# Hybrid mLSTM and differential-attention layer with a routed mixture of experts

A Trainium2 kernel in Tile, and a series of changes to it. Each change is traced through the code, then its result is given.

The kernel takes 256 tokens and 256 context tokens through a modulated norm, an mLSTM branch and a differential-attention branch, a gated merge, an output projection, a router with 32 experts and a final norm. Most projection weights stream over the sync queue into the four-slot `ring`; each `Chunk` splits them into two F32R parts and accumulates three matmuls per block in `acc` banks. Between chunk steps `work.tick()` advances generators for the modulation, gates and attention, and `need` ticks until a named generator has ended. Experts run in pairs with one-hot gather and scatter matmuls over 64 rows each, and a conditional loop serves experts with more rows. The framework derives waits from the recorded accesses of each tile, and a tile gets a slot of its tag at its first write, once an earlier tile has released one.

## The inputs

The reference program's inputs, by name, type and shape:

~~~text
x: float32 [1, 256, 1024]
c: float32 [1, 1024]
ctx: float32 [1, 256, 1024]
c_ctx: float32 [1024]
ada_w: float32 [1, 1024, 6144]
ada_b: float32 [1, 6144]
norm1_g: float32 [1, 1024]
norm2_g: float32 [1, 1024]
w_in: float32 [1, 1024, 8208]
mlstm_gate_b: float32 [1, 16]
mlstm_norm_g: float32 [1, 4, 256]
diff_lambda: float32 [1, 4, 64]
diff_norm_g: float32 [1, 8, 128]
w_branch_a: float32 [1, 1024, 1024]
w_branch_b: float32 [1, 1024, 1024]
w_out: float32 [1, 1024, 1024]
router_w: float32 [1, 1024, 32]
router_b: float32 [1, 32]
exp_w1: float32 [1, 32, 1024, 2048]
exp_b1: float32 [1, 32, 2048]
exp_w2: float32 [1, 32, 1024, 1024]
exp_b2: float32 [1, 32, 1024]
final_norm_g: float32 [1024]
~~~

## The kernel

This version passes the check below. Parts that the changes do not touch are left out, as marked.

~~~python
from contextlib import ExitStack
import numpy as np
import concourse.bass as bass
import concourse.tile as tile
from concourse import mybir
from concourse.bass import ds
from concourse._compat import with_exitstack
F32 = mybir.dt.float32
F32R = mybir.dt.float32r
BF16 = mybir.dt.bfloat16
I32 = mybir.dt.int32
AF = mybir.ActivationFunctionType
OP = mybir.AluOpType
AX = mybir.AxisListType
PSUM = bass.MemoryType.PSUM
DRAM = bass.MemoryType.DRAM
D = 1024
KT = D // 128
T = 256
CTX = 256
E = 32
CAP = 64
EPS = 1e-6
LAM_INIT = 0.2
NEG = -1.0e30
R1, R2, LOOK = 4, 14, 2
PER_M, PER_D = 5, 5
FAR = 4096.0
ORDER = (1, 2, 3, 12, 0, 0, 0, 0, 5, 6, 10, 7, 4, 11, 8, 9, 13, 14)
C_MQ, C_MK, C_MV, C_G, C_O, C_DQ, C_DK, C_DV, C_P8, C_P9 = (
    0, 512, 1024, 2048, 2064, 3088, 4112, 5136, 6160, 7184)
K_ID, K_TRI, K_IOTA, K_FOLD = 0, 128, 256, 320
K_N = 352
F_MF, F_MB, F_COS, F_SIN = 0, 256, 512, 768
F_N = 1024
SWAP16 = [(i + 16) % 32 for i in range(32)]
def const_blocks():
# ... lines 38 to 48 left out
    t = np.arange(T)
    inv = np.float32(10000.0) ** (-np.arange(16, dtype=np.float32) / np.float32(16))
    row = (t // 64).astype(np.float32)
    col = (t % 64).astype(np.float32)
# ... lines 53 to 58 left out
    def __init__(self):
        self.live = []
    def add(self, gen):
        self.live.append(gen)
        return gen
    def tick(self):
        for g in list(self.live):
            if next(g, self) is self:
                self.live.remove(g)
    def finish(self, name, named):
        while name not in named or named[name] in self.live:
            self.tick()
def pipe(units, period):
    units, live, t = list(units), [], 0
    while units or live:
        if units and t % period == 0:
            live.append(units.pop(0))
        for g in list(live):
            if next(g, pipe) is pipe:
                live.remove(g)
        t += 1
        yield
@with_exitstack
def hybrid_layer(ctx: ExitStack, tc, a, out, dbg=None):
# ... lines 83 to 86 left out
    ENG = mybir.EngineType
    ctx.enter_context(tc.manual_schedule())
    def dump(name, ap):
        if dbg and name in dbg:
            nc.gpsimd.dma_start(dbg[name], ap)
    def lanes(ap):
        return ap.bitcast(F32)
    def rsqrt(y, v, t):
# ... lines 95 to 102 left out
    def rstd_of(pool_, ssq, n, shape, name):
        v = pool_.tile(shape, F32, name=name + "v", bufs=1)
        y = pool_.tile(shape, F32, name=name + "y", bufs=1)
        t = pool_.tile(shape, F32, name=name + "t", bufs=1)
        dve.tensor_scalar(v, ssq, 1.0 / n, EPS, op0=OP.mult, op1=OP.add)
        rsqrt(y, v, t)
        return y
    def bcast(dst, src, off=0, n=D):
        nc.gpsimd.dma_start(dst, bass.AP(tensor=src.tensor, offset=src.offset + off, ap=[[0, 128], [1, n]]))
    keep = ctx.enter_context(tc.tile_pool(name="keep", bufs=1))
    ring = ctx.enter_context(tc.tile_pool(name="ring", bufs=R1))
    dram = ctx.enter_context(tc.tile_pool(name="dram", bufs=1, space=DRAM))
    def piece(src_ap, k, n, pool_=None, tile_=None):
        w = tile_ if tile_ is not None else (pool_ or ring).tile([128, 2048], F32, name="w", tag="w")
        v = w[:, 0:k * n].rearrange("p (k n) -> p k n", k=k)
        nc.sync.dma_start(v, src_ap)
        return v
    fr = ExitStack()
    early = ctx.enter_context(tc.tile_pool(name="early", bufs=1))
    four = fr.enter_context(tc.tile_pool(name="four", bufs=3))
    tmp2 = fr.enter_context(tc.tile_pool(name="tmp2", bufs=6))
    big = fr.enter_context(tc.tile_pool(name="big", bufs=9))
    stg = fr.enter_context(tc.tile_pool(name="stg", bufs=3))
    sm = fr.enter_context(tc.tile_pool(name="sm", bufs=1))
    upool = fr.enter_context(tc.tile_pool(name="upool", bufs=1))
    ps_acc = ctx.enter_context(tc.tile_pool(name="ps_acc", bufs=4, space=PSUM))
    ps_s = fr.enter_context(tc.tile_pool(name="ps_s", bufs=1, space=PSUM))
    ps_p = fr.enter_context(tc.tile_pool(name="ps_p", bufs=2, space=PSUM))
    def b8(shape, name, dtype=F32):
        return big.tile(shape, dtype, name=name, tag="b8")
    def f4(shape, name):
        return four.tile(shape, F32, name=name, tag="f4")
    def t2(shape, name):
        return tmp2.tile(shape, F32, name=name, tag="t2")
    def acc():
        return ps_acc.tile([128, 512], F32, name="acc", tag="acc")
    def pp():
        return ps_p.tile([128, 512], F32, name="pp", tag="pp")
    cst = keep.tile([128, K_N], F32, name="cst")
    x1 = keep.tile([128, 2, D], F32, name="x1")
    u2 = keep.tile([128, 2, D], F32, name="u2")
    gate = keep.tile([128, 2, E], F32, name="gate")
    sel = keep.tile([128, 2, E], BF16, name="sel")
    posm = keep.tile([128, 2, E], F32, name="posm")
    cnt = keep.tile([1, 1], I32, name="cnt")
    ones = keep.tile([128, 128], F32, name="ones")
    ident = cst[:, K_ID:K_ID + 128]
    fcst = early.tile([128, F_N], F32, name="fcst", tag="ea")
    cc = sm.tile([128, KT, 2], F32, name="cc")
    nc.sync.dma_start(cc, a["cT"])
    nc.sync.dma_start(cst, a["consts"])
    nc.sync.dma_start(x1, a["x"].rearrange("(m p) d -> p m d", p=128))
    xc = b8([128, 2, D], "xc")
    nc.sync.dma_start(xc, a["ctx"].rearrange("(m p) d -> p m d", p=128))
    small = {}
    def load_small(*names):
        for n in names:
            small[n] = sm.tile(list(a[n].shape), F32, name=n)
            nc.sync.dma_start(small[n], a[n])
    load_small("ng1T", "ada_bT")
    sil = sm.tile([128, KT, 32], F32, name="sil")
    pool.memset(sil, 0.0)
    pool.memset(ones, 1.0)
    trib = sm.tile([128, 128], BF16, name="trib")
    oneb = sm.tile([128, 128], BF16, name="oneb")
    B2T = sm.tile([128, KT], F32, name="B2T")
    th = sm.tile([128, KT, 2], F32, name="th")
# ... lines 170 to 172 left out
    ssq = sm.tile([128, 4], F32, name="ssq1")
# ... lines 174 to 184 left out
    S0 = ps_s.tile([128, 2, 512], F32, name="S", tag="S")
    A1 = sm.tile([128, 2, KT], F32, name="A1")
    B1 = sm.tile([128, 2, KT], F32, name="B1")
# ... lines 188 to 191 left out
    def ada_load(n):
        for _ in range(n):
            if quarters:
                j, h = quarters.pop(0)
                w = ring.tile([128, 2048], F32, name="w", tag="w")
                v = w.rearrange("p (k s n) -> p k s n", k=4, s=2)
                for s in range(2):
                    nc.sync.dma_start(v[:, :, s], a["ada_w"][512 * h:512 * h + 512, 1024 * s + 256 * j:1024 * s + 256 * j + 256]
                                      .rearrange("(k p) n -> p k n", p=128))
                aw[j, h] = v
# ... lines 202 to 218 left out
    uh = upool.tile([128, KT, 512], F32R, name="uh")
    ul = upool.tile([128, KT, 512], F32R, name="ul")
    us, xt = {}, {}
    def xpose(k):
        xt[k] = pp()
        for m in range(4):
            mm(xt[k][:, m * 128:(m + 1) * 128], xm[m][:, k * 128:(k + 1) * 128], dg[m], start=True, stop=True)
    def u_first(k):
        us[k] = t2([128, 512], "u")
        for m, s in ((0, slice(256, 512)), (1, slice(0, 256))):
            if k % 2 == 0:
                dve.tensor_scalar(us[k][:, s], xt[k][:, s], A1[:, m, k:k + 1], B1[:, m, k:k + 1],
                                  op0=OP.mult, op1=OP.add)
            else:
                act.activation(us[k][:, s], xt[k][:, s], AF.Identity, scale=A1[:, m, k:k + 1], bias=B1[:, m, k:k + 1])
    def u_second(k):
        act.copy(uh[:, k], us[k])
        dve.tensor_tensor(out=ul[:, k], in0=us[k], in1=lanes(uh[:, k]), op=OP.subtract)
    work = Work()
    mrow = dram.tile([8, 512], F32, name="mrow")
    def ada_rest():
        for b in (1, 2):
            sums = b8([128, 4, 512], "sums")
            for k in range(KT):
                w = piece(a["ada_w"][k * 128:(k + 1) * 128, 2048 * b:2048 * b + 2048].rearrange("p (k n) -> p k n", k=4),
                          4, 512)
                yield
                for g in range(4):
                    if k == 0:
                        dve.tensor_scalar(sums[:, g], w[:, g], sil[:, k, 0:1], None, op0=OP.mult)
                    else:
                        dve.scalar_tensor_tensor(sums[:, g], w[:, g], sil[:, k, 0:1], sums[:, g], op0=OP.mult, op1=OP.add)
                    yield
            m = t2([128, 512], "adab")
            nc.sync.dma_start(m, bass.AP(tensor=a["ada_b"].tensor, offset=a["ada_b"].offset + 2048 * b,
                                         ap=[[512, 4], [0, 32], [1, 512]]))
            yield
            yield
            ps = pp()
            for g in range(4):
                mm(ps[32 * g:32 * g + 32], ones[:, 0:32], sums[:, g], start=True, stop=True)
            dve.tensor_tensor(out=m, in0=ps, in1=m, op=OP.add)
            nc.gpsimd.dma_start(mrow[4 * b - 4:4 * b], m[0:128:32])
    Gc = sm.tile([128, 4, 64], F32, name="Gc")
    enm = sm.tile([128, 2, 64], F32, name="enm")
    gG = early.tile([64, 512], F32, name="gG", tag="eb")
    gN = early.tile([64, 512], F32, name="gN", tag="ec")
    nlam = sm.tile([128, 1], F32, name="nlam")
    def lam_work():
        lamr = t2([128, 256], "lamr")
        bcast(lamr, a["lam"], n=256)
        yield
        lp = t2([128, 64], "lp")
        le = sm.tile([128, 2], F32, name="le")
        for i in range(2):
            dve.scalar_tensor_tensor(lp, lamr[:, i * 128:i * 128 + 64], 1.0, lamr[:, i * 128 + 64:i * 128 + 128],
                                     op0=OP.mult, op1=OP.mult, accum_out=le[:, i:i + 1])
        act.activation(le, le, AF.Exp)
        dve.scalar_tensor_tensor(nlam, le[:, 1:2], -LAM_INIT, le[:, 0:1], op0=OP.add, op1=OP.subtract)
    def gates_work(pg):
        gf = t2([64, 512], "gf")
        gi = t2([64, 512], "gi")
        for dst, r in ((gf, 0), (gi, 64)):
            act.copy(dst[0:32], pg[r:r + 32])
# ... lines 283 to 292 left out
        dve.scalar_tensor_tensor(gf, gf, 0.0, ge, op0=OP.min, op1=OP.subtract)
        gF = t2([64, 512], "gF")
        dve.tensor_tensor_scan(gF, gf, gf, 0.0, op0=OP.add, op1=OP.min)
        yield
        pool.tensor_tensor(out=gi, in0=gi, in1=gF, op=OP.subtract)
        yield
        gM = t2([64, 512], "gM")
        dve.tensor_tensor_scan(gM, gi, gi, 0.0, op0=OP.max, op1=OP.max)
        yield
        pool.tensor_tensor(out=gF[:, 256:512], in0=gF[:, 256:512], in1=gM[:, 256:512], op=OP.add)
        for r, rv in ((slice(0, 32), 1), (slice(32, 64), -1)):
            for h in range(2):
                pool.tensor_copy(gG[r, h * 256:h * 256 + 256], gi[r, h * 256:h * 256 + 256][:, ::rv])
            pool.tensor_scalar(gN[r, 0:256], gM[r, 256:512][:, ::rv], -1.0, None, op0=OP.mult)
            pool.tensor_copy(gN[r, 256:512], gF[r, 256:512][:, ::rv])
            yield
        for _ in range(4):
            yield
        pt = pp()
        for b in range(4):
            tr(pt[:, b * 64:b * 64 + 64], gG[:, b * 128:b * 128 + 128], ident[0:64, 0:64])
        for b in range(2):
            tr(pt[:, 256 + b * 64:256 + b * 64 + 64], gN[:, 256 + b * 128:256 + b * 128 + 128], ident[0:64, 0:64])
        dve.tensor_copy(Gc, pt[:, 0:256].rearrange("p (b r) -> p b r", b=4))
        act.activation(enm, pt[:, 256:384].rearrange("p (b r) -> p b r", b=2), AF.Exp, scale=-1.0)
    St = {}
    hm_ = []
    dd = sm.tile([128, 2, 8], F32, name="dd")
    def mlstm_unit(h, d):
        if not hm_:
            hm_.append(b8([128, 2, 4, 256], "hm"))
        hm = hm_[0]
        if d == 0:
            St[h] = ps_s.tile([128, 4, 256], F32, name="S", tag="S")
            for b in range(4):
                mm(St[h][:, b], mk[:, h, b * 128:b * 128 + 128], mq[:, h], start=True, stop=True)
        S = St[h]
        r = 32 * d + h
# ... lines 331 to 373 left out
    ssm = sm.tile([128, 2, 4], F32, name="ssm")
    def to_chan(src, gcol, vh, vl, ks):
        for k in ks:
            p = pp()
# ... lines 378 to 398 left out
    sso = sm.tile([128, 2, 8], F32, name="sso")
    def diff_unit(c, h, tt):
        if not od_:
            od_.append(b8([128, 2, 8, 128], "od"))
        od = od_[0]
        dq, dk, dv = dqs[c], dks[c], dvs[c]
        S = ps_s.tile([128, 2, 512], F32, name="S", tag="S")
        for m in range(2):
            mm(S[:, m], dq[64 * m:64 * m + 64, h, tt * 128:tt * 128 + 128], dk[64 * m:64 * m + 64, h],
               start=True, stop=True)
        yield
        mx = sm.tile([128, 8], F32, name="mx", bufs=2)
        dve.tensor_reduce(out=mx[:, 0:2], in_=S, op=OP.max, axis=AX.X)
        dve.tensor_scalar(mx[:, 0:2], mx[:, 0:2], -0.125, None, op0=OP.mult)
        P = [t2([128, 512], "P") for _ in range(2)]
        for m in (1, 0):
            act.activation(P[m], S[:, m], AF.Exp, scale=0.125, bias=mx[:, m:m + 1], accum_out=mx[:, 2 + m:3 + m])
        yield
        yield
        dve.reciprocal(mx[:, 5:6], mx[:, 3:4])
        dve.tensor_tensor(out=mx[:, 5:6], in0=mx[:, 5:6], in1=nlam, op=OP.mult)
        dve.tensor_scalar(P[1], P[1], mx[:, 5:6], None, op0=OP.mult)
        dve.reciprocal(mx[:, 4:5], mx[:, 2:3])
        dve.scalar_tensor_tensor(P[0], P[0], mx[:, 4:5], P[1], op0=OP.mult, op1=OP.add)
        yield
        yield
        yield
        pa = pp()
        for b in range(4):
            tr(pa[:, b * 128:b * 128 + 128], P[0][:, b * 128:b * 128 + 128], ident)
        aT = t2([128, 512], "aT")
        act.copy(aT, pa)
        yield
        yield
        po = pp()
        for b in range(4):
            mm(po[:, 0:128], aT[:, b * 128:b * 128 + 128], dv[:, b, h * 128:h * 128 + 128],
               start=(b == 0), stop=(b == 3))
        yield
        hh = 4 * c + h
        dve.tensor_copy(od[:, tt, hh], po[:, 0:128])
        j = t2([128, 128], "junk3")
        act.activation(j, po[:, 0:128], AF.Square, accum_out=sso[:, tt, hh:hh + 1])
    def diff_post(c):
        od = od_[0]
        rso = rstd_of(sm, sso[:, :, 4 * c:4 * c + 4], 128, [128, 2, 4], "rso%d" % c)
        yield
        dve.tensor_tensor(out=od[:, :, 4 * c:4 * c + 4], in0=od[:, :, 4 * c:4 * c + 4],
                          in1=rso[:, :, :, None].to_broadcast([128, 2, 4, 128]), op=OP.mult)
        yield
        if c == 0:
            br["bh"] = b8([128, KT, 256], "bh", F32R)
            br["bl"] = b8([128, KT, 256], "bl", F32R)
        yield from to_chan(lambda tt, k: od[:, tt, k], dng8, br["bh"], br["bl"], range(4 * c, 4 * c + 4))
    ALLT, LAT = (0, 512), (256, 512)
    w_in = a["w_in"]
    class Chunk:
        def __init__(self, src, c0, kind, toks, evac, u=None, done=None, before=None, width=512, tail=None,
                     later=None, place=None):
            self.place = place
            self.ws = {}
            self.src, self.c0, self.kind, self.toks, self.evac = src, c0, kind, toks, evac
            self.u = u or (lambda: (uh, ul))
            self.done, self.before, self.width, self.tail, self.later = done, before, width, tail, later
            self.st = {}
            self.n = (toks[1] - toks[0]) // 128 if kind == "tok" else width // 128
            self.half = kind == "chan" and toks[1] - toks[0] == 256
            self.ticks = 1 if width < 512 else self.n * (2 if toks[1] - toks[0] == 512 and kind == "chan" else
                                                         2 if kind == "tok" else 1) // 4
        def load(self, i):
            self.ws[i] = piece(self.src[i * 512:i * 512 + 512, self.c0:self.c0 + 512]
                               .rearrange("(k p) n -> p k n", p=128), 4, 512,
                               tile_=self.place(i) if self.place else None)
        def split(self, k):
            n = self.width
            if n < 512:
                if k == 0:
                    self.w = piece(self.src, KT, n)
                raw = self.w[:, k]
            else:
                if k % 4 == 0 and k // 4 not in self.ws:
                    self.load(k // 4)
                raw = self.ws[k // 4][:, k % 4]
            wh = stg.tile([128, 512], F32R, name="wh")
            wl = stg.tile([128, 512], F32R, name="wl")
# ... lines 484 to 486 left out
        def step(self, k):
            if k == 0:
                self.ps = [acc() for _ in range(self.n // 2 if self.half else self.n)]
            vh, vl = self.u()
            wh, wl = self.st.pop(k)
            st, sp = k == 0, k == KT - 1 and self.tail is None
            t0, t1 = self.toks
            for j in range(self.n):
                if self.kind == "tok":
                    s = slice(t0 + j * 128, t0 + j * 128 + 128)
                    mm(self.ps[j], vh[:, k, s], wh, start=st, stop=False)
                    mm(self.ps[j], vh[:, k, s], wl, start=False, stop=False)
                    mm(self.ps[j], vl[:, k, s], wh, start=False, stop=sp)
                else:
                    c = slice(j * 128, j * 128 + 128)
                    if self.half:
                        o, f, g = self.ps[j // 2][:, j % 2 * 256:j % 2 * 256 + 256], st and j % 2 == 0, True
                    else:
                        o, f, g = self.ps[j], st, False
                    mm(o, wh[:, c], vh[:, k, t0:t1], start=f, stop=False, skip_group_check=g)
                    mm(o, wh[:, c], vl[:, k, t0:t1], start=False, stop=False, skip_group_check=g)
                    mm(o, wl[:, c], vh[:, k, t0:t1], start=False, stop=sp, skip_group_check=g)
            if k == KT - 1:
                if self.tail:
                    self.tail(self.ps)
                for j, p in enumerate(self.ps):
                    self.evac(j, p)
                if self.later:
                    work.add(self.later(self.ps))
                if self.done:
                    self.done()
    chunks = []
    def add(*args, **kw):
        chunks.append(Chunk(*args, **kw))
    named = {}
    def start(name, gen):
        named[name] = work.add(gen)
    def need(*names):
        def f():
            for n in names:
                work.finish(n, named)
        return f
    def two(t, k):
        return t[:, k:k + 2].rearrange("p k t -> p (k t)")
    mk = b8([128, 4, 512], "mk")
    mng5 = sm.tile([128, KT], F32, name="mng5")
    dng8 = sm.tile([128, KT], F32, name="dng8")
# ... lines 534 to 544 left out
    add(a["w_g"], 0, "chan", ALLT, lambda j, p: start("gates", gates_work(p)), width=128,
        tail=lambda ps: mm(ps[0], small["gate_b"], ones[0:1, 0:1].to_broadcast([1, 512]), start=False, stop=True))
    mv = []
    for c in range(2):
        v = b8([128, 4, 2, 258], "mv")
        mv.append(v)
        pool.memset(v[:, :, :, 256:257], 1.0)
        pool.memset(v[:, :, :, 257:258], 0.0)
        def ev_v(j, p, v=v):
            (act.copy if j % 2 else dve.tensor_copy)(v[:, j, :, 0:256], p.rearrange("p (h d) -> p h d", h=2))
        add(w_in, C_MV + 512 * c, "tok", ALLT, ev_v)
    mq = f4([128, 4, 256], "mq")
    def attention():
        yield from pipe([mlstm_unit(h, d) for h in range(4) for d in range(2)], PER_M)
        while og is None:
            yield
        start("mp", mlstm_post())
        for c in range(2):
            while c not in dvs:
                yield
            yield from pipe([diff_unit(c, h, tt) for h in range(4) for tt in range(2)], PER_D)
            start("dp%d" % c, diff_post(c))
    def start_m():
        need("gates")()
        start("attn", attention())
    add(w_in, C_MQ, "chan", LAT, lambda j, p: act.mul(two(mq, 2 * j), p, 128 ** -0.5), done=start_m)
    cosb = fcst[:, F_COS:F_COS + 256]
    sinb = fcst[:, F_SIN:F_SIN + 256]
    dks, dqs, dvs = {}, {}, {}
    def rope(x):
        n = x.shape[1]
        t = t2([128, n, 256], "rt")
        cb, sb = (v[:, None, :].to_broadcast([128, n, 256]) for v in (cosb, sinb))
        for i in range(n):
# ... lines 579 to 582 left out
    def rope_work(x):
        for i in range(2):
            yield
            rope(x[:, 2 * i:2 * i + 2])
    def diff_chunks(c):
        def ev_k(j, p):
            if j == 0:
                dks[c] = b8([128, 4, 512], "dk")
            (act.copy if j % 2 else dve.tensor_copy)(dks[c][:, j], p)
        add(w_in, C_DK + 512 * c, "chan", ALLT, ev_k, later=lambda ps: rope_work(dks[c][:, :, 256:512]))
        def ev_q(j, p):
            if j == 0:
                dqs[c] = f4([128, 4, 256], "dq")
            act.copy(two(dqs[c], 2 * j), p)
        add(w_in, C_DQ + 512 * c, "chan", LAT, ev_q, later=lambda ps: rope_work(dqs[c]))
        def ev_v(j, p):
            if j == 0:
                dvs[c] = b8([128, 4, 512], "dv")
            (act.copy if j % 2 else dve.tensor_copy)(dvs[c][:, j], p)
# ... lines 602 to 604 left out
    for c in range(2):
        def ev_g(j, p, c=c):
            if not og_:
                og_.append(b8([128, 2, D], "og"))
            s = slice(c * 512, c * 512 + 512)
            act.activation(og_[0][:, j, s], p, AF.Tanh, scale=0.5)
            pool.tensor_scalar(og_[0][:, j, s], og_[0][:, j, s], 1.0, None, op0=OP.add)
        def start_p():
            nonlocal og
            og = og_[0]
        add(w_in, C_O + 512 * c, "tok", LAT, ev_g, done=start_p if c else None)
    og = None
    diff_chunks(1)
    t8, t9 = [], []
    for t, c0 in ((t8, C_P8), (t9, C_P9)):
        for c in range(2):
            def ev_t(j, p, t=t, c=c):
                if not t:
                    t.append(b8([128, KT, 256], "tg"))
                act.activation(two(t[0], 4 * c + 2 * j), p, AF.Tanh, scale=0.5)
            add(w_in, c0 + 512 * c, "chan", LAT, ev_t)
    for c in range(2):
        def ev_a(j, p, c=c):
            t = two(t8[0], 4 * c + 2 * j)
            dve.scalar_tensor_tensor(t, t, 1.0, p, op0=OP.add, op1=OP.mult)
        add(a["w_a"], 512 * c, "chan", (0, 256), ev_a, u=lambda: (br["ah"], br["al"]),
            before=None if c else (lambda: (need("ada")(), load_rows())))
    b1_ = []
    def before_b():
        b1_.append(early.tile([128, 512], F32, name="b1s", tag="eb"))
        nc.sync.dma_start(b1_[0], a["b1"])
        router_const()
        for i in range(2):
            chunks[-1].load(i)
    for c in range(2):
        def ev_b(j, p, c=c):
            k = 4 * c + 2 * j
            if k == 0:
                br["yh"] = b8([128, KT, 256], "yh", F32R)
                br["yl"] = b8([128, KT, 256], "yl", F32R)
            t = two(t9[0], k)
            dve.scalar_tensor_tensor(t, t, 1.0, p, op0=OP.add, op1=OP.mult)
        def late_b(ps, c=c):
            for j in range(2):
                k = 4 * c + 2 * j
                t, yh = two(t8[0], k), two(br["yh"], k)
                pool.tensor_tensor(out=t, in0=t, in1=two(t9[0], k), op=OP.add)
                act.copy(yh, t)
                dve.tensor_tensor(out=two(br["yl"], k), in0=t, in1=lanes(yh), op=OP.subtract)
                yield
            if c:
                for i in range(2):
                    yield from scaled_columns(chunks[-1].ws[i])
        add(a["w_b"], 512 * c, "chan", (0, 256), ev_b, u=lambda: (br["bh"], br["bl"]),
            before=need("attn", "dp0", "dp1") if c == 0 else before_b, later=late_b)
    rows_ = []
    def router_const():
        p = pp()
        for k in range(KT):
            mm(p[:, 0:E], B2T[:, k:k + 1].to_broadcast([128, 128]), small["rw"][:, k], start=(k == 0), stop=False)
        mm(p[:, 0:E], ones[0:1, 0:128], small["rb"], start=False, stop=True)
        act.copy(Rc, p[:, 0:E])
    def load_rows():
        rows = upool.tile([128, 4, D], F32, name="rows", tag="uh")
        rows_.append(rows)
        for i in range(3):
            bcast(rows[:, i], mrow, i * D)
        bcast(rows[:, 3], a["ng2"])
        nc.gpsimd.dma_start(B2T, bass.AP(tensor=mrow.tensor, offset=mrow.offset + D, ap=[[1, 128], [128, KT]]))
        pool.tensor_scalar(rows[:, 0], rows[:, 0], 0.5, None, op0=OP.mult)
        pool.tensor_scalar(rows[:, 2], rows[:, 2], 1.0, None, op0=OP.add)
        pool.tensor_tensor(out=rows[:, 2], in0=rows[:, 2], in1=rows[:, 3], op=OP.mult)
    wo_ = []
    def place_o(c, i):
        if c:
            return b8([128, 2048], "wo")
        if not wo_:
            wo_.append(upool.tile([128, 2, 2048], F32, name="wo", tag="ul"))
        return wo_[0][:, i]
    ss2 = sm.tile([128, 4], F32, name="ss2")
    Rc = sm.tile([128, E], F32, name="Rc")
    def biased(bias):
        G = [acc() for _ in range(2)]
        for f in range(4):
            mm(G[f // 2][64 * (f % 2):64 * (f % 2) + 64], *bias(f), start=True, stop=False)
        return G
    def bias_of(e):
        return biased(lambda f: (ident[:, f * E + e:f * E + e + 1].to_broadcast([128, CAP]), b1_[0]))
    rs2_ = []
    u2T_, plg_ = [], []
    def router_turn(c, tt):
        if not u2T_:
            u2T_.append(upool.tile([128, 2, KT, 128], F32, name="u2T", tag="ul"))
# ... lines 698 to 703 left out
    def router_part(c, tt):
        for k in range(4 * c, 4 * c + 4):
            mm(plg_[0][tt][:, 0:E], u2T_[0][:, tt, k], small["rw"][:, k], start=(k == 0), stop=(k == KT - 1))
    def scaled_columns(v):
        for k in range(4):
            yield
            pool.tensor_tensor(out=v[:, k], in0=v[:, k], in1=rows_[0][:, 0, 512:1024], op=OP.mult)
    for c in range(2):
        def late_o(ps, c=c):
            s = slice(c * 512, c * 512 + 512)
            rows = rows_[0]
            for j in range(2):
# ... lines 716 to 718 left out
                else:
                    dve.tensor_tensor(out=x1[:, j, s], in0=x1[:, j, s], in1=ps[j], op=OP.add)
                if c == 0:
                    yield
                dve.tensor_tensor(out=u2[:, j, s], in0=x1[:, j, s], in1=rows[:, 2, s], op=OP.mult)
                if c == 0:
                    yield
            for j in range(2):
                act.activation(ps[j], x1[:, j, s], AF.Square, accum_out=ss2[:, 2 * c + j:2 * c + j + 1])
            if c == 1:
                sst = sm.tile([128, 2], F32, name="sst")
                dve.tensor_tensor(out=sst, in0=ss2[:, 0:2], in1=ss2[:, 2:4], op=OP.add)
                rs2_.append(rstd_of(sm, sst, D, [128, 2], "rs2"))
            for j in range(2):
                if c == 0:
                    yield
                router_turn(c, j)
            if c == 0:
                yield
            for j in range(2):
                router_part(c, j)
        add(a["w_o"], 512 * c, "tok", (0, 256), lambda j, p: None, u=lambda: (br["yh"], br["yl"]),
            later=late_o, place=lambda i, c=c: place_o(c, i))
    steps = [(ch, k) for ch in chunks for k in range(KT)]
    first = chunks[0]
    ada_load(2)
    first.load(0)
    ada_load(2)
    first.load(1)
    for j in range(4):
        ks = (2 * j, 2 * j + 1)
        for k in ks:
            xpose(k)
        if j:
            first.step(2 * j - 2)
        for k in ks:
            first.split(k)
        ada_first(j)
        ada_load(2)
        for k in ks:
            u_first(k)
        for k in ks:
            u_second(k)
        if j:
            first.step(2 * j - 1)
    ahead = KT
    for i, (ch, k) in enumerate(steps):
        if i < KT - 2:
            continue
        while ahead <= min(i + LOOK, len(steps) - 1):
            steps[ahead][0].split(steps[ahead][1])
            ahead += 1
        if k == 0 and ch.before:
            ch.before()
        ch.step(k)
        for _ in range(ch.ticks):
            work.tick()
    while work.live:
        work.tick()
    dump("x1", x1)
    rows = rows_[0]
    plg, rs2 = plg_[0], rs2_[0]
    G0 = bias_of(0)
    def u2_dve(tt, hf):
        s = slice(hf * 512, hf * 512 + 512)
        dve.scalar_tensor_tensor(u2[:, tt, s], u2[:, tt, s], rs2[:, tt:tt + 1], rows[:, 1, s], op0=OP.mult, op1=OP.add)
    def u2_act(tt, hf):
        s = slice(hf * 512, hf * 512 + 512)
        act.activation(u2[:, tt, s], u2[:, tt, s], AF.Copy, scale=rs2[:, tt:tt + 1])
        pool.tensor_tensor(out=u2[:, tt, s], in0=u2[:, tt, s], in1=rows[:, 1, s], op=OP.add)
    u2_dve(0, 0)
    u2_act(1, 0)
    u2_act(1, 1)
    lgp = sm.tile([128, 2, E], F32, name="lgp")
# ... lines 793 to 795 left out
    def onehots(P, pcols, n):
        dve.tensor_tensor(out=P, in0=iota[:, None, None, :].to_broadcast([128, 2, n, CAP]),
                          in1=pcols[:, :, :, None].to_broadcast([128, 2, n, CAP]), op=OP.is_equal)
    P0 = keep.tile([128, 2, 2, CAP], F32, name="P0")
    top = sm.tile([128, 2, 8], F32, name="top")
    gt = sm.tile([128, 2, E], F32, name="gt")
    eq = sm.tile([128, 2, E], F32, name="eq")
    ngt = sm.tile([128, 2, 4], F32, name="ngt")
    ce = sm.tile([128, 2, E], F32, name="ce")
# ... lines 805 to 814 left out
    off = sm.tile([128, 2, E], F32, name="off", tag="ce")
# ... lines 816 to 828 left out
    def gates_of():
# ... lines 830 to 837 left out
        cmx = sm.tile([1, 8], F32, name="cmx")
# ... lines 839 to 841 left out
    gates_of()
    fr.close()
    tp = lambda name, bufs, **kw: ctx.enter_context(tc.tile_pool(name=name, bufs=bufs, reuse_waits="tile", **kw))
    ring2 = [tp("ring2_%d" % i, 1) for i in range(R2)]
    mo = tp("mo", 1)
    mt = tp("mt", 1)
    ps_m = tp("ps_m", 1, space=PSUM)
    nth = [0]
    def epiece(src, k, n):
        i = nth[0] % (R1 + R2)
        nth[0] += 1
        return piece(src, k, n, tile_=slot(i))
    def slot(i):
        if ORDER[i] == 0:
            return ring.tile([128, 2048], F32, name="w", tag="w")
        return slot2(ORDER[i])
    def slot2(i):
        return ring2[i - 1].tile([128, 2048 + 16 * (3 < i < 13)], F32, name="v%d_" % i)[:, 0:2048]
    bank1 = lambda n, bufs=1: ps_m.tile([128, 512], F32, name=n, tag=n, bufs=bufs)
    g2r = early.tile([128, D], F32, name="g2r", tag="ea")
    nc.sync.dma_start(g2r, bass.AP(tensor=mrow.tensor, offset=mrow.offset + 3 * D, ap=[[0, 128], [1, D]]))
    b2s = mo.tile([E, D], F32, name="b2s", tag="b2")
    nc.gpsimd.dma_start(b2s, a["b2"])
    gT = early.tile([E, 256], F32, name="gT", tag="ec")
    def gather(P, n):
        XG = mt.tile([128, KT, n * CAP], F32, name="XG", tag="XG")
        for hf in range(2):
            p = bank1("pga", 2).rearrange("p (k s) -> p k s", k=4)
            for kk in range(4):
                k = hf * 4 + kk
                for tt in range(2):
                    mm(p[:, kk, 0:n * CAP], u2[:, tt, k * 128:k * 128 + 128],
                       P[:, tt].rearrange("p e s -> p (e s)"), start=(tt == 0), stop=(tt == 1))
            (act.copy if hf else dve.tensor_copy)(XG[:, hf * 4:hf * 4 + 4], p[:, :, 0:n * CAP])
        return XG
    def gated(P, gcols, n):
        PG = mt.tile([128, 2, n + 1, CAP], F32, name="PG", tag="PG")
        dve.tensor_tensor(out=PG[:, :, 0:n], in0=P, in1=gcols[:, :, :, None].to_broadcast([128, 2, n, CAP]),
                          op=OP.mult)
        pool.tensor_copy(PG[:, :, n], PG[:, :, 0])
        return PG
    def transposed(PG, n):
        PGT = mt.tile([128, 4, 128], F32, name="PGT", tag="PGT", bufs=2)
        p4 = bank1("ptr")
        for i in range(4):
            s = i // 2 if n == 2 else 0
            tr(p4[:, i * 128:i * 128 + 128], PG[:, i % 2, s:s + 2].rearrange("p e s -> p (e s)"), ident)
        act.copy(PGT.rearrange("p i t -> p (i t)"), p4)
        return PGT
    def expert(XG, sw, G, w1p, w2p, between):
# ... lines 892 to 896 left out
        g = mt.tile([128, 512], F32, name="eg")
        s = mt.tile([128, 512], F32, name="es")
        l = mt.tile([128, 512], F32, name="el")
# ... lines 900 to 908 left out
        aT_ = mt.tile([128, 4, 128], F32, name="eaT")
        act.copy(aT_.rearrange("p j s -> p (j s)"), pt_)
        Y = bank1("py")
        for kf in range(KT):
            w = w2p(kf)
            fh, j = kf // 4, kf % 4
            for dh in range(2):
                r = 64 * (dh ^ sw)
                mm(Y[r:r + 64], aT_[:, j, fh * 64:fh * 64 + 64], w[:, dh * 512:dh * 512 + 512],
                   start=(kf == 0), stop=(kf == KT - 1))
        return Y
    def evac_y(Y2, Y, sw):
        for dh in range(2):
            r = slice(64 * (dh ^ sw), 64 * (dh ^ sw) + 64)
            dve.tensor_tensor(out=Y2[r, dh], in0=Y[r], in1=g2r[r, dh * 512:dh * 512 + 512], op=OP.mult)
    def scatter(PGT, Y2, parts):
        for dh in range(2):
            for tt in range(2):
                p = acc()
                mm(p, PGT[parts[dh], 2 * dh + tt, :], Y2[parts[dh], dh], start=True, stop=True)
                s = slice(dh * 512, dh * 512 + 512)
                dve.tensor_tensor(out=x1[:, tt, s], in0=x1[:, tt, s], in1=p, op=OP.add)
    def pair_in(pr):
        P = mt.tile([128, 2, 2, CAP], F32, name="P", tag="P")
        onehots(P, posm[:, :, 2 * pr:2 * pr + 2], 2)
        return P, gated(P, gate[:, :, 2 * pr:2 * pr + 2], 2)
    XG = gather(P0, 2)
    PG = gated(P0, gate[:, :, 0:2], 2)
    def out_bias():
# ... lines 938 to 941 left out
        for dh in range(2):
            s = slice(dh * 512, dh * 512 + 512)
            for tt in range(2):
                p = acc()
                mm(p, gT[:, tt * 128:tt * 128 + 128], b2s[:, s], start=True, stop=True)
                t = mt.tile([128, 512], F32, name="es")
                dve.tensor_tensor(out=t, in0=p, in1=g2r[:, s], op=OP.mult)
                dve.tensor_tensor(out=x1[:, tt, s], in0=x1[:, tt, s], in1=t, op=OP.add)
    pend = PGT = None
    full = (slice(0, 128), slice(0, 128))
    for pr in range(E // 2):
        nxt = {}
        Y2 = mt.tile([128, 2, 512], F32, name="Y2")
        for sw in range(2):
            e = 2 * pr + sw
            w2c = {}
            def w1p(k):
                return epiece(a["w1"][e, k * 128:(k + 1) * 128, :].rearrange("p (k n) -> p k n", k=1), 1, 2048)[:, 0]
            def w2p(kf):
                if kf % 2 == 0:
                    w2c[0] = epiece(a["w2"][e, kf * 128:kf * 128 + 256, :].rearrange("(k p) n -> p k n", p=128),
                                    2, 1024)
                return w2c[0][:, kf % 2]
# ... lines 965 to 977 left out
            Y = expert(XG, sw, G0 if e == 0 else bias_of(e), w1p, w2p, between)
            evac_y(Y2, Y, sw)
        pend = nxt["PGT0"] if pr == 0 else PGT, Y2, full
        if pr == 1:
            fng = mo.tile([128, D], F32, name="fng", tag="b2")
            nc.sync.dma_start(fng, bass.AP(tensor=a["fng"].tensor, offset=a["fng"].offset, ap=[[0, 128], [1, D]]))
        if "XG" in nxt:
            XG, PGT = nxt["XG"], nxt["PGT"]
    scatter(*pend)
    most = nc.values_load(cnt[0:1, 0:1], min_val=0, max_val=T)
    with tc.If(most > CAP):
        scr = dram.tile([E, 2, 128, 2], F32, name="scr")
# ... lines 990 to 992 left out
        with tc.For_i(0, E, 1) as e:
            pg2 = mt.tile([128, 2, 2], F32, name="pg2")
# ... lines 995 to 997 left out
            for r in range(1, T // CAP):
                dve.tensor_scalar(pg2[:, 0], pg2[:, 0], -float(CAP), None, op0=OP.add)
                P = mt.tile([128, 2, 1, CAP], F32, name="P", tag="P")
                onehots(P, pg2[:, 0, :, None], 1)
                XG = gather(P, 1)
                PGT = transposed(gated(P, pg2[:, 1, :, None], 1), 1)
                w2c = {}
                def w1p(k):
                    return piece(a["w1"][ds(e, 1), k * 128:(k + 1) * 128, :].rearrange("o p n -> p o n"),
                                 1, 2048, tile_=slot2(2 + k % 8))[:, 0]
                def w2p(kf):
                    if kf % 2 == 0:
                        w2c[0] = piece(a["w2"][ds(e, 1), kf * 128:kf * 128 + 256, :]
                                       .rearrange("o (k p) n -> p (o k) n", p=128), 2, 1024,
                                       tile_=slot2(10 + kf // 2))
                    return w2c[0][:, kf % 2]
                Y = expert(XG, 0, biased(lambda f: (ones[0:1, 0:CAP], b1e[:, f])), w1p, w2p, lambda: None)
                Y2 = mt.tile([128, 2, 512], F32, name="Y2")
                evac_y(Y2, Y, 0)
                scatter(PGT, Y2, (slice(0, 64), slice(64, 128)))
    ssf = mt.tile([128, 4], F32, name="ssf")
    for dh in range(2):
        for tt in range(2):
            s = slice(dh * 512, dh * 512 + 512)
            j = mt.tile([128, 512], F32, name="es")
            act.activation(j, x1[:, tt, s], AF.Square, accum_out=ssf[:, 2 * dh + tt:2 * dh + tt + 1])
            pool.tensor_tensor(out=x1[:, tt, s], in0=x1[:, tt, s], in1=fng[:, s], op=OP.mult)
    sft = mt.tile([128, 2], F32, name="sft")
    dve.tensor_tensor(out=sft, in0=ssf[:, 0:2], in1=ssf[:, 2:4], op=OP.add)
    rsf = rstd_of(mt, sft, D, [128, 2], "rsf")
    for tt in range(2):
        dve.tensor_scalar(x1[:, tt], x1[:, tt], rsf[:, tt:tt + 1], None, op0=OP.mult)
        nc.sync.dma_start(out[tt * 128:(tt + 1) * 128, :], x1[:, tt])
def layout(i):
    f = lambda v: np.ascontiguousarray(np.asarray(v, dtype=np.float32))
    kt = lambda v: f(np.asarray(v).reshape(KT, 128).T)
    r = {}
    r["x"] = f(i["x"]).reshape(T, D)
    r["ctx"] = f(i["ctx"]).reshape(CTX, D)
    r["cT"] = f(np.stack([kt(i["c"]), kt(i["c_ctx"])], axis=-1))
    r["consts"], r["fconsts"] = const_blocks()
    r["ada_w"] = f(i["ada_w"]).reshape(D, 6 * D)
    r["ada_b"] = f(i["ada_b"]).reshape(6 * D)
    r["ada_bT"] = f(f(i["ada_b"]).reshape(48, 128)[0:16].T).reshape(128, 2, KT)
    r["ng1T"] = kt(i["norm1_g"])
    r["ng2"] = f(i["norm2_g"]).reshape(D)
    w_in = f(i["w_in"]).reshape(D, -1)
    r["w_in"] = w_in
    wg = np.zeros((D, 128), np.float32)
    gb = np.zeros((1, 128), np.float32)
    b = f(i["mlstm_gate_b"]).reshape(4, 4)
    for src, dst in ((1, 0), (3, 32), (0, 64), (2, 96)):
        wg[:, dst:dst + 4] = w_in[:, C_G + 4 * src:C_G + 4 * src + 4]
        gb[0, dst:dst + 4] = b[src]
    r["w_g"] = f(wg.reshape(KT, 128, 128).transpose(1, 0, 2))
    r["gate_b"] = gb
    r["mngT"] = kt(i["mlstm_norm_g"])
    r["dngT"] = kt(i["diff_norm_g"])
    r["lam"] = f(i["diff_lambda"]).reshape(256)
    r["w_a"] = f(i["w_branch_a"]).reshape(D, D)
    r["w_b"] = f(i["w_branch_b"]).reshape(D, D)
    r["w_o"] = f(i["w_out"]).reshape(D, D)
    r["rw"] = f(f(i["router_w"]).reshape(KT, 128, E).transpose(1, 0, 2))
    r["rb"] = f(i["router_b"]).reshape(1, E)
    r["w1"] = f(i["exp_w1"]).reshape(E, D, 2 * D)
    r["b1"] = f(f(i["exp_b1"]).reshape(E, 4, 512).transpose(1, 0, 2)).reshape(128, 512)
    r["w2"] = f(i["exp_w2"]).reshape(E, D, D)
    r["b2"] = f(i["exp_b2"]).reshape(E, D)
    r["fng"] = f(i["final_norm_g"]).reshape(D)
    return r
def kernel(**inputs):
# ... lines 1069 to 1072 left out
    for name, v in layout(inputs).items():
        arrays["in_%s_dram" % name] = v
        args[name] = nc.dram_tensor("in_%s_dram" % name, v.shape, F32, kind="ExternalInput").ap()
    out = nc.dram_tensor("out_0_dram", (T, D), F32, kind="ExternalOutput").ap()
# ... lines 1077 to 1081 left out
~~~

## The check

Each version is built for the chip and then run in the instruction-level simulator with its race detector on. The run must end, and the outputs must be finite and agree with the reference within bounds. A version can fail by a data race (a PSUM bank conflict among them), a semaphore race, a deadlock, NaN or inf, wrong values, a read of memory that it has not written, or a refusal by the build. The simulator fills memory that was never written with NaN and refuses most reads of bytes that still belong to an earlier tile. Tile gives a tile its slot at its first write; tiles of one tag take their slots in the order in which the code first writes them, while other ready work may be reordered; a deadlock over slots is found when the kernel is built.

## Change 1, to the kernel above

~~~diff
--- before.py
+++ after.py
@@ -922,8 +922,8 @@
             r = slice(64 * (dh ^ sw), 64 * (dh ^ sw) + 64)
             dve.tensor_tensor(out=Y2[r, dh], in0=Y[r], in1=g2r[r, dh * 512:dh * 512 + 512], op=OP.mult)
     def scatter(PGT, Y2, parts):
-        for dh in range(2):
-            for tt in range(2):
+        for tt in range(2):
+            for dh in range(2):
                 p = acc()
                 mm(p, PGT[parts[dh], 2 * dh + tt, :], Y2[parts[dh], dh], start=True, stop=True)
                 s = slice(dh * 512, dh * 512 + 512)
@@ -1015,19 +1015,25 @@
                 Y2 = mt.tile([128, 2, 512], F32, name="Y2")
                 evac_y(Y2, Y, 0)
                 scatter(PGT, Y2, (slice(0, 64), slice(64, 128)))
-    ssf = mt.tile([128, 4], F32, name="ssf")
-    for dh in range(2):
-        for tt in range(2):
-            s = slice(dh * 512, dh * 512 + 512)
-            j = mt.tile([128, 512], F32, name="es")
-            act.activation(j, x1[:, tt, s], AF.Square, accum_out=ssf[:, 2 * dh + tt:2 * dh + tt + 1])
+    ssf = mt.tile([128, 2, 2], F32, name="ssf")
+    parts = [(tt, dh, slice(dh * 512, dh * 512 + 512)) for tt in range(2) for dh in range(2)]
+    for tt, dh, s in parts:
+        j = mt.tile([128, 512], F32, name="el" if tt else "es")
+        if tt:
+            dve.scalar_tensor_tensor(j, x1[:, tt, s], 1.0, x1[:, tt, s], op0=OP.mult, op1=OP.mult,
+                                     accum_out=ssf[:, tt, dh:dh + 1])
+        else:
+            act.activation(j, x1[:, tt, s], AF.Square, accum_out=ssf[:, tt, dh:dh + 1])
+    sft = mt.tile([128, 2], F32, name="sft")
+    dve.tensor_tensor(out=sft, in0=ssf[:, :, 0], in1=ssf[:, :, 1], op=OP.add)
+    rsf = rstd_of(mt, sft, D, [128, 2], "rsf")
+    for tt, dh, s in parts:
+        if dh == 0:
             pool.tensor_tensor(out=x1[:, tt, s], in0=x1[:, tt, s], in1=fng[:, s], op=OP.mult)
-    sft = mt.tile([128, 2], F32, name="sft")
-    dve.tensor_tensor(out=sft, in0=ssf[:, 0:2], in1=ssf[:, 2:4], op=OP.add)
-    rsf = rstd_of(mt, sft, D, [128, 2], "rsf")
-    for tt in range(2):
-        dve.tensor_scalar(x1[:, tt], x1[:, tt], rsf[:, tt:tt + 1], None, op0=OP.mult)
-        nc.sync.dma_start(out[tt * 128:(tt + 1) * 128, :], x1[:, tt])
+            act.activation(x1[:, tt, s], x1[:, tt, s], AF.Copy, scale=rsf[:, tt:tt + 1])
+        else:
+            dve.scalar_tensor_tensor(x1[:, tt, s], x1[:, tt, s], rsf[:, tt:tt + 1], fng[:, s], op0=OP.mult, op1=OP.mult)
+        nc.sync.dma_start(out[tt * 128:(tt + 1) * 128, s], x1[:, tt, s])
 def layout(i):
     f = lambda v: np.ascontiguousarray(np.asarray(v, dtype=np.float32))
     kt = lambda v: f(np.asarray(v).reshape(KT, 128).T)
~~~

The change makes `tt` the outer loop of `scatter` and rewrites the final norm, splitting the squares between engines by `tt` and the scaling by half row, and storing each half separately. Two things are to be checked: whether each half of `x1` is multiplied by `fng` and `rsf` exactly once before its store, and whether all four columns of `ssf` are written and summed by `tt` into `sft`.

`parts` lists four triples, one for each half row of `x1`. In the last loop a half with `dh == 0` is multiplied by `fng[:, s]` on Pool and then scaled by `rsf[:, tt:tt + 1]` on ScalarE. A half with `dh == 1` gets both factors in one `dve.scalar_tensor_tensor`. Each store names the same `x1[:, tt, s]` and follows those writes in code, so it waits on them. Every half is therefore multiplied once by each factor, and the four stores cover all of `out`.

The squares are traced in an earlier loop, so each in-place write waits for the square that reads its half. For `tt` = 0 ScalarE fills `ssf[:, 0, 0]` and `ssf[:, 0, 1]`; for `tt` = 1 VectorE fills `ssf[:, 1, 0]` and `ssf[:, 1, 1]` from x · 1.0 · x. `sft` adds `ssf[:, :, 0]` and `ssf[:, :, 1]`, which leaves one full-row sum per `tt`.

In `scatter` all indices come from `tt` and `dh`, and its four adds hit four disjoint blocks, so their order does not alter any sum.

Verdict: it passes the check.

Result: the version passed the check.

## Change 2, on top of change 1

~~~diff
--- before.py
+++ after.py
@@ -656,7 +656,7 @@
                 for i in range(2):
                     yield from scaled_columns(chunks[-1].ws[i])
         add(a["w_b"], 512 * c, "chan", (0, 256), ev_b, u=lambda: (br["bh"], br["bl"]),
-            before=need("attn", "dp0", "dp1") if c == 0 else before_b, later=late_b)
+            before=need("dp0") if c == 0 else before_b, later=late_b)
     rows_ = []
     def router_const():
         p = pp()
~~~

The change makes the first `w_b` chunk wait for "dp0" alone, where it waited for "attn", "dp0" and "dp1". Two things are to be checked: whether columns 4 to 7 of `br["bh"]` and `br["bl"]` are written before `step` reads them, and whether the `b8` slots taken by `yh` and `yl` are released by readers issued before their first writes.

Columns 4 to 7 of `bh` and `bl` have one writer, `diff_post(1)`, which `attention` starts after its second `pipe` of `diff_unit`s. A `diff_unit` has nine yields and the eighth unit enters at t = 35, so one pipe takes 45 ticks. Counted from the step that sets `og`, the first pipe fills ticks 1 to 45, tick 46 starts "dp0" and the second pipe, and tick 91 is the first that can start "dp1". Its two yields put `to_chan` no sooner than tick 94.

From that same step to the first `w_b` step the chunks give 1 + 40 + 32 + 16 = 89 ticks. `need("dp0")` covers columns 0 to 3 only, and each `w_b` step gives one tick. Unless a `need` has to tick, step k = 4 is thus issued after 93 ticks, and its matmul reads `vh[:, 4, t0:t1]`, which is `bh`. No earlier write exists to wait on, so the bytes there still belong to an earlier `b8` tile.

`yh` and `yl` are first written in `late_b`, added only at k = 7. Then `od`, one `dk`, one `dv`, two `tg`, `bh` and `bl` can still be needed, seven of nine slots. Slots are not the fault.

Verdict: it reads memory that it has not written, or goes out of bounds.

Result: the version read memory that it had not written, or went out of bounds.

~~~text
RuntimeError: Attempt to read data for sbuf tensor bh_3042 (id: 458) accessed memory that's potentially conflicting with
  - hm_1191 (line 132, id: 196)
~~~

## Change 3, to the kernel above

This one passes the check and is taken as given; a later change starts from it.

~~~diff
--- before.py
+++ after.py
@@ -26,7 +26,9 @@
 R1, R2, LOOK = 4, 14, 2
 PER_M, PER_D = 5, 5
 FAR = 4096.0
-ORDER = (1, 2, 3, 12, 0, 0, 0, 0, 5, 6, 10, 7, 4, 11, 8, 9, 13, 14)
+HOMES = dict(xc=[0], wk=[1, 2], mk=[3], mv=[4, 5], sums=[6, 7], hm=[8], dk=[1, 3], dv=[2, 4], og=[0], ah=[6], al=[7],
+             od=[5], tg=[8, 0], bh=[1], bl=[2], yh=[3], yl=[4], wo=[6, 7])
+ORDER = (1, 2, 3, 9, 0, 0, 0, 0, 5, 6, 12, 4, 10, 11, 7, 8, 13, 14)
 C_MQ, C_MK, C_MV, C_G, C_O, C_DQ, C_DK, C_DV, C_P8, C_P9 = (
     0, 512, 1024, 2048, 2064, 3088, 4112, 5136, 6160, 7184)
 K_ID, K_TRI, K_IOTA, K_FOLD = 0, 128, 256, 320
@@ -121,7 +123,8 @@
     early = ctx.enter_context(tc.tile_pool(name="early", bufs=1))
     four = fr.enter_context(tc.tile_pool(name="four", bufs=3))
     tmp2 = fr.enter_context(tc.tile_pool(name="tmp2", bufs=6))
-    big = fr.enter_context(tc.tile_pool(name="big", bufs=9))
+    big = [fr.enter_context(tc.tile_pool(name="big%d" % i, bufs=1)) for i in range(9)]
+    homes = {k: list(v) for k, v in HOMES.items()}
     stg = fr.enter_context(tc.tile_pool(name="stg", bufs=3))
     sm = fr.enter_context(tc.tile_pool(name="sm", bufs=1))
     upool = fr.enter_context(tc.tile_pool(name="upool", bufs=1))
@@ -129,7 +132,7 @@
     ps_s = fr.enter_context(tc.tile_pool(name="ps_s", bufs=1, space=PSUM))
     ps_p = fr.enter_context(tc.tile_pool(name="ps_p", bufs=2, space=PSUM))
     def b8(shape, name, dtype=F32):
-        return big.tile(shape, dtype, name=name, tag="b8")
+        return big[homes[name].pop(0)].tile(shape, dtype, name=name, tag="b8")
     def f4(shape, name):
         return four.tile(shape, F32, name=name, tag="f4")
     def t2(shape, name):
@@ -249,6 +252,7 @@
                     else:
                         dve.scalar_tensor_tensor(sums[:, g], w[:, g], sil[:, k, 0:1], sums[:, g], op0=OP.mult, op1=OP.add)
                     yield
+                    if g == 3: yield
             m = t2([128, 512], "adab")
             nc.sync.dma_start(m, bass.AP(tensor=a["ada_b"].tensor, offset=a["ada_b"].offset + 2048 * b,
                                          ap=[[512, 4], [0, 32], [1, 512]]))
@@ -306,7 +310,7 @@
             pool.tensor_scalar(gN[r, 0:256], gM[r, 256:512][:, ::rv], -1.0, None, op0=OP.mult)
             pool.tensor_copy(gN[r, 256:512], gF[r, 256:512][:, ::rv])
             yield
-        for _ in range(4):
+        for _ in range(12):
             yield
         pt = pp()
         for b in range(4):
@@ -457,6 +461,7 @@
                      later=None, place=None):
             self.place = place
             self.ws = {}
+            self.mid = None
             self.src, self.c0, self.kind, self.toks, self.evac = src, c0, kind, toks, evac
             self.u = u or (lambda: (uh, ul))
             self.done, self.before, self.width, self.tail, self.later = done, before, width, tail, later
@@ -623,12 +628,19 @@
                     t.append(b8([128, KT, 256], "tg"))
                 act.activation(two(t[0], 4 * c + 2 * j), p, AF.Tanh, scale=0.5)
             add(w_in, c0 + 512 * c, "chan", LAT, ev_t)
+    def loads_a():
+        load_rows()
+        for i in range(2):
+            chunks[-2].load(i)
+        g2r = early.tile([128, D], F32, name="g2r", tag="ea")
+        rows_.append(g2r)
+        nc.sync.dma_start(g2r, bass.AP(tensor=mrow.tensor, offset=mrow.offset + 3 * D, ap=[[0, 128], [1, D]]))
     for c in range(2):
         def ev_a(j, p, c=c):
             t = two(t8[0], 4 * c + 2 * j)
             dve.scalar_tensor_tensor(t, t, 1.0, p, op0=OP.add, op1=OP.mult)
         add(a["w_a"], 512 * c, "chan", (0, 256), ev_a, u=lambda: (br["ah"], br["al"]),
-            before=None if c else (lambda: (need("ada")(), load_rows())))
+            before=loads_a if c else need("ada"))
     b1_ = []
     def before_b():
         b1_.append(early.tile([128, 512], F32, name="b1s", tag="eb"))
@@ -656,7 +668,7 @@
                 for i in range(2):
                     yield from scaled_columns(chunks[-1].ws[i])
         add(a["w_b"], 512 * c, "chan", (0, 256), ev_b, u=lambda: (br["bh"], br["bl"]),
-            before=need("attn", "dp0", "dp1") if c == 0 else before_b, later=late_b)
+            before=need("dp0") if c == 0 else before_b, later=late_b)
     rows_ = []
     def router_const():
         p = pp()
@@ -739,7 +751,10 @@
                 router_part(c, j)
         add(a["w_o"], 512 * c, "tok", (0, 256), lambda j, p: None, u=lambda: (br["yh"], br["yl"]),
             later=late_o, place=lambda i, c=c: place_o(c, i))
-    steps = [(ch, k) for ch in chunks for k in range(KT)]
+    chunks[-4].mid = need("attn", "dp1")
+    steps = [(ch, k) for ch in chunks[:-4] for k in range(KT)]
+    steps += [(ch, k) for ks in (range(4), range(4, KT)) for ch in chunks[-4:-2] for k in ks]
+    steps += [(ch, k) for ch in chunks[-2:] for k in range(KT)]
     first = chunks[0]
     ada_load(2)
     first.load(0)
@@ -770,6 +785,8 @@
             ahead += 1
         if k == 0 and ch.before:
             ch.before()
+        if k == 4 and ch.mid:
+            ch.mid()
         ch.step(k)
         for _ in range(ch.ticks):
             work.tick()
@@ -856,10 +873,9 @@
             return ring.tile([128, 2048], F32, name="w", tag="w")
         return slot2(ORDER[i])
     def slot2(i):
-        return ring2[i - 1].tile([128, 2048 + 16 * (3 < i < 13)], F32, name="v%d_" % i)[:, 0:2048]
+        return ring2[i - 1].tile([128, 2048 + 16 * (i - 4 in HOMES["mv"])], F32, name="v%d_" % i)[:, 0:2048]
     bank1 = lambda n, bufs=1: ps_m.tile([128, 512], F32, name=n, tag=n, bufs=bufs)
-    g2r = early.tile([128, D], F32, name="g2r", tag="ea")
-    nc.sync.dma_start(g2r, bass.AP(tensor=mrow.tensor, offset=mrow.offset + 3 * D, ap=[[0, 128], [1, D]]))
+    g2r = rows_[1]
     b2s = mo.tile([E, D], F32, name="b2s", tag="b2")
     nc.gpsimd.dma_start(b2s, a["b2"])
     gT = early.tile([E, 256], F32, name="gT", tag="ec")
~~~

## Change 4, to the kernel above

~~~diff
--- before.py
+++ after.py
@@ -237,6 +237,10 @@
     work = Work()
     mrow = dram.tile([8, 512], F32, name="mrow")
     def ada_rest():
+        adab = f4([128, 2, 512], "adab")
+        for b in range(2):
+            nc.sync.dma_start(adab[:, b, :], bass.AP(tensor=a["ada_b"].tensor, offset=a["ada_b"].offset + 2048 * b + 2048,
+                                                     ap=[[512, 4], [0, 32], [1, 512]]))
         for b in (1, 2):
             sums = b8([128, 4, 512], "sums")
             for k in range(KT):
@@ -248,16 +252,13 @@
                         dve.tensor_scalar(sums[:, g], w[:, g], sil[:, k, 0:1], None, op0=OP.mult)
                     else:
                         dve.scalar_tensor_tensor(sums[:, g], w[:, g], sil[:, k, 0:1], sums[:, g], op0=OP.mult, op1=OP.add)
-                    yield
-            m = t2([128, 512], "adab")
-            nc.sync.dma_start(m, bass.AP(tensor=a["ada_b"].tensor, offset=a["ada_b"].offset + 2048 * b,
-                                         ap=[[512, 4], [0, 32], [1, 512]]))
-            yield
-            yield
+                    if g % 2:
+                        yield
             ps = pp()
             for g in range(4):
                 mm(ps[32 * g:32 * g + 32], ones[:, 0:32], sums[:, g], start=True, stop=True)
-            dve.tensor_tensor(out=m, in0=ps, in1=m, op=OP.add)
+            m = t2([128, 512], "mod")
+            dve.tensor_tensor(out=m, in0=ps, in1=adab[:, b - 1, :], op=OP.add)
             nc.gpsimd.dma_start(mrow[4 * b - 4:4 * b], m[0:128:32])
     Gc = sm.tile([128, 4, 64], F32, name="Gc")
     enm = sm.tile([128, 2, 64], F32, name="enm")
@@ -565,7 +566,7 @@
             yield from pipe([diff_unit(c, h, tt) for h in range(4) for tt in range(2)], PER_D)
             start("dp%d" % c, diff_post(c))
     def start_m():
-        need("gates")()
+        need("ada", "gates")()
         start("attn", attention())
     add(w_in, C_MQ, "chan", LAT, lambda j, p: act.mul(two(mq, 2 * j), p, 128 ** -0.5), done=start_m)
     cosb = fcst[:, F_COS:F_COS + 256]
@@ -628,7 +629,7 @@
             t = two(t8[0], 4 * c + 2 * j)
             dve.scalar_tensor_tensor(t, t, 1.0, p, op0=OP.add, op1=OP.mult)
         add(a["w_a"], 512 * c, "chan", (0, 256), ev_a, u=lambda: (br["ah"], br["al"]),
-            before=None if c else (lambda: (need("ada")(), load_rows())))
+            before=None if c else (lambda: load_rows()))
     b1_ = []
     def before_b():
         b1_.append(early.tile([128, 512], F32, name="b1s", tag="eb"))
~~~

The change loads both `ada_b` blocks into an `f4` tile `adab` up front, cuts the yields per weight piece in `ada_rest` from five to three, and moves the wait for "ada" to `start_m`. Two things are to be checked: whether `adab`, `mq` and both `dq` tiles share three `four` slots without a cycle, and whether `ada_rest` can run to its end inside `start_m`.

`adab` is first written by the two DMAs at the head of `ada_rest`, and `mq` by its own chunk's evacuation, which comes before `done=start_m`. That is two of three `four` slots. The last read of `adab` is the add for `b` = 2, and `need("ada", "gates")` issues it before `attention` is started and before any `dk` or `dq` chunk. That add waits only on `ps`, the DMA and a `t2` slot for `m`, none of them held for an attention, `dk` or `dq` instruction, so the slot comes back without help from later code. The printed `mq` reads end with the unit h = 3, d = 0 on tick 31 of `attention`; the second `dq` is first written after 80 ticks. No wait points forward.

`finish` calls `tick()` until the generator has left `work.live`. `ada_rest` has 2 · 8 · 3 = 48 yields and needs `ring`, `b8`, `pp` and `t2` slots. Two steps of lookahead leave at most one piece of the next chunk in `ring`, so three slots circulate, each freed by four VectorE reads. The reads of the first `sums` and first `ps` are issued before the second pair is written.

`load_rows` still runs before the first `w_a` chunk, which comes after `start_m`, so `mrow` is complete for it.

Verdict: it passes the check.

Result: the version passed the check.

## Change 5, on top of change 3

~~~diff
--- before.py
+++ after.py
@@ -938,8 +938,8 @@
             r = slice(64 * (dh ^ sw), 64 * (dh ^ sw) + 64)
             dve.tensor_tensor(out=Y2[r, dh], in0=Y[r], in1=g2r[r, dh * 512:dh * 512 + 512], op=OP.mult)
     def scatter(PGT, Y2, parts):
-        for dh in range(2):
-            for tt in range(2):
+        for tt in range(2):
+            for dh in range(2):
                 p = acc()
                 mm(p, PGT[parts[dh], 2 * dh + tt, :], Y2[parts[dh], dh], start=True, stop=True)
                 s = slice(dh * 512, dh * 512 + 512)
@@ -1031,19 +1031,25 @@
                 Y2 = mt.tile([128, 2, 512], F32, name="Y2")
                 evac_y(Y2, Y, 0)
                 scatter(PGT, Y2, (slice(0, 64), slice(64, 128)))
-    ssf = mt.tile([128, 4], F32, name="ssf")
-    for dh in range(2):
-        for tt in range(2):
-            s = slice(dh * 512, dh * 512 + 512)
-            j = mt.tile([128, 512], F32, name="es")
-            act.activation(j, x1[:, tt, s], AF.Square, accum_out=ssf[:, 2 * dh + tt:2 * dh + tt + 1])
+    ssf = mt.tile([128, 2, 2], F32, name="ssf")
+    parts = [(tt, dh, slice(dh * 512, dh * 512 + 512)) for tt in range(2) for dh in range(2)]
+    for tt, dh, s in parts:
+        j = mt.tile([128, 512], F32, name="el" if tt else "es")
+        if tt:
+            dve.scalar_tensor_tensor(j, x1[:, tt, s], 1.0, x1[:, tt, s], op0=OP.mult, op1=OP.mult,
+                                     accum_out=ssf[:, tt, dh:dh + 1])
+        else:
+            act.activation(j, x1[:, tt, s], AF.Square, accum_out=ssf[:, tt, dh:dh + 1])
+    sft = mt.tile([128, 2], F32, name="sft")
+    dve.tensor_tensor(out=sft, in0=ssf[:, :, 0], in1=ssf[:, :, 1], op=OP.add)
+    rsf = rstd_of(mt, sft, D, [128, 2], "rsf")
+    for tt, dh, s in parts:
+        if dh == 0:
             pool.tensor_tensor(out=x1[:, tt, s], in0=x1[:, tt, s], in1=fng[:, s], op=OP.mult)
-    sft = mt.tile([128, 2], F32, name="sft")
-    dve.tensor_tensor(out=sft, in0=ssf[:, 0:2], in1=ssf[:, 2:4], op=OP.add)
-    rsf = rstd_of(mt, sft, D, [128, 2], "rsf")
-    for tt in range(2):
-        dve.tensor_scalar(x1[:, tt], x1[:, tt], rsf[:, tt:tt + 1], None, op0=OP.mult)
-        nc.sync.dma_start(out[tt * 128:(tt + 1) * 128, :], x1[:, tt])
+            act.activation(x1[:, tt, s], x1[:, tt, s], AF.Copy, scale=rsf[:, tt:tt + 1])
+        else:
+            dve.scalar_tensor_tensor(x1[:, tt, s], x1[:, tt, s], rsf[:, tt:tt + 1], fng[:, s], op0=OP.mult, op1=OP.mult)
+        nc.sync.dma_start(out[tt * 128:(tt + 1) * 128, s], x1[:, tt, s])
 def layout(i):
     f = lambda v: np.ascontiguousarray(np.asarray(v, dtype=np.float32))
     kt = lambda v: f(np.asarray(v).reshape(KT, 128).T)
~~~

The change swaps the loops of `scatter` and rewrites the final norm to work and store by half row, with the squares and scaling split between engines. Two things are to be checked: whether `scatter` still pairs each `PGT` block and `Y2` half with its part of `x1`, and whether each half of `x1` gets `fng` and `rsf` once, after its square is read.

`transposed` fills block i of `PGT` from token tile `i % 2` and, for two experts, from `PG` entries starting at `i // 2`; entries are ordered 0, 1, 0. Block `2 * dh + tt` therefore has rows for experts (0, 1) when `dh` = 0 and (1, 0) when `dh` = 1. `evac_y` puts expert `sw`, half `dh`, at row 64 · (`dh ^ sw`) of `Y2[:, dh]`, which is the same order. `scatter` still takes both operands and the target `x1[:, tt, s]` from `dh` and `tt`, and its four targets are disjoint, so swapping the loops keeps every pairing and every sum.

In the tail, all four squares are traced before any scaling, so each in-place write to `x1` waits for the square of that half. They fill all four elements of `ssf`, and `sft` adds the two `dh` columns for each `tt`. The `dh == 0` halves get `fng` on Pool and `rsf` on ScalarE; the `dh == 1` halves get both in one VectorE instruction. Each half receives each factor once, and its store follows in the same iteration and waits for those writes.

Verdict: it passes the check.

Result: the version passed the check.

## Change 6, to the kernel above

~~~diff
--- before.py
+++ after.py
@@ -623,12 +623,19 @@
                     t.append(b8([128, KT, 256], "tg"))
                 act.activation(two(t[0], 4 * c + 2 * j), p, AF.Tanh, scale=0.5)
             add(w_in, c0 + 512 * c, "chan", LAT, ev_t)
+    def loads_a():
+        load_rows()
+        for i in range(2):
+            chunks[-2].load(i)
+        g2r = early.tile([128, D], F32, name="g2r", tag="ea")
+        rows_.append(g2r)
+        nc.sync.dma_start(g2r, bass.AP(tensor=mrow.tensor, offset=mrow.offset + 3 * D, ap=[[0, 128], [1, D]]))
     for c in range(2):
         def ev_a(j, p, c=c):
             t = two(t8[0], 4 * c + 2 * j)
             dve.scalar_tensor_tensor(t, t, 1.0, p, op0=OP.add, op1=OP.mult)
         add(a["w_a"], 512 * c, "chan", (0, 256), ev_a, u=lambda: (br["ah"], br["al"]),
-            before=None if c else (lambda: (need("ada")(), load_rows())))
+            before=loads_a if c else need("ada"))
     b1_ = []
     def before_b():
         b1_.append(early.tile([128, 512], F32, name="b1s", tag="eb"))
~~~

The change moves `load_rows` to the second `w_a` chunk, and there also preloads the first `w_o` weights and a `g2r` tile. Two things are to be checked: whether the last `rope` read of `fcst` is issued before `g2r` is written under tag "ea", and whether the last readers of `ul` and `uh` are issued before `wo` and `rows` are written.

`cosb` and `sinb` are columns of `fcst`, and `rope` reads them. The last `rope_work` is added at step 7 of the second `dq` chunk; it yields twice and is through on its third tick. Up to the second `w_a` chunk there follow 1 + 16 ticks for that step and the `dv` chunk, 32 for the four tanh chunks and 8 for the first `w_a` chunk, 57 in all. Both `rope` calls are thus issued before `loads_a` writes `g2r` under "ea". The readers of the columns at `F_MF` and `F_MB` are not printed; if they are in `mlstm_unit`, the last such unit enters on tick 36 of `attention`, and `loads_a` comes at least 137 ticks after `start_m`. That copy has no reader, so its DMA alone releases the slot for the later `g2r`.

`uh` and `ul` are read by `step` in chunks that keep the default `u`. The last of these is the second `C_P9` chunk, and all eight steps of the first `w_a` chunk, which reads `ah` and `al`, come between it and `loads_a`. `rows` and `wo` wait only on reads already issued.

`need("ada")` stands before the first `w_a` chunk, so both writes to `mrow` precede its reads here. `rows_[0]` is still `rows`, and its first users, `late_b` for c = 1 and `late_o`, come later. `split` finds both `ws` entries and loads nothing again.

Verdict: it passes the check.

Result: the version passed the check.

## Change 7, on top of change 4

~~~diff
--- before.py
+++ after.py
@@ -252,8 +252,12 @@
                         dve.tensor_scalar(sums[:, g], w[:, g], sil[:, k, 0:1], None, op0=OP.mult)
                     else:
                         dve.scalar_tensor_tensor(sums[:, g], w[:, g], sil[:, k, 0:1], sums[:, g], op0=OP.mult, op1=OP.add)
-                    if g % 2:
-                        yield
+                    yield
+            m = t2([128, 512], "adab")
+            nc.sync.dma_start(m, bass.AP(tensor=a["ada_b"].tensor, offset=a["ada_b"].offset + 2048 * b,
+                                         ap=[[512, 4], [0, 32], [1, 512]]))
+            yield
+            yield
             ps = pp()
             for g in range(4):
                 mm(ps[32 * g:32 * g + 32], ones[:, 0:32], sums[:, g], start=True, stop=True)
~~~

The change restores a yield after every group in `ada_rest` and a per-block load of `ada_b` into a `t2` tile, while the sum still reads the `f4` tile `adab`. Two things are to be checked: whether the `t2` tile that is loaded but never read gives its slot back, and whether the longer `ada_rest` can still end inside `start_m` with its slots available.

The restored `m = t2([128, 512], "adab")` has one access, the DMA that fills it. A tile is released once all its accessors are done, so this slot returns when that DMA completes, although nothing reads it. `m` is then bound to the tile "mod", which the add writes and the gpsimd DMA reads. `ada_rest` takes two `t2` slots per block from a pool of six, and neither release depends on an instruction issued later.

Each block now yields 8 · 5 + 2 = 42 times, 84 in total. `start_m` calls `need("ada", "gates")`, and `finish` keeps ticking until the generator has left `work.live`, so a larger count only adds ticks inside that call. Each ring piece is freed by four VectorE reads issued in the next ticks, while the next chunk's lookahead holds at most one of four slots. The four matmuls on the first `sums` are issued before the second `sums` is written, and each `ps` is read by the add that follows it.

The last read of the `f4` tile `adab` is thus issued before `attention` starts and before either `dq` is written, so its slot is released independently of them.

Verdict: it passes the check.

Result: the version passed the check.
